# A change to a kernel

A Trainium2 kernel in raw Bass. Each change is traced through the code before it is run; then its result is given, and at the end why.

## The inputs

From the reference program:

~~~python
D_MODEL = 1024
BATCH = 1
SEQ = 512
DEPTH = 1
PLE_DIM = 256
D_MIX = D_MODEL
W_GRP = D_MIX // 4
N_HEADS_GRP = 4
HEAD_DIM = W_GRP // N_HEADS_GRP
GMLP_CHUNK = 128
RGLRU_CONV = 4
RGLRU_C = 8.0
HGRN_CHUNK = 64
POOL_WINDOWS = (2, 4, 8, 16)
D_FF = 2816
FFN_CONV = 3
EPS = 1e-6
COLS_A = 2 * W_GRP
COLS_B = 2 * W_GRP
COLS_C = 4 * W_GRP
COLS_D = W_GRP
OFF_B = COLS_A
OFF_C = OFF_B + COLS_B
OFF_D = OFF_C + COLS_C
D_PROJ = OFF_D + COLS_D
DEPTH_2 = 2
HEAD_DIM_2 = 64
ATTN_Q_HEADS = 8
ATTN_KV_HEADS = 2
ATTN_GROUP = ATTN_Q_HEADS // ATTN_KV_HEADS
ATTN_WIDTH = ATTN_Q_HEADS * HEAD_DIM_2
ATTN_KV_WIDTH = ATTN_KV_HEADS * HEAD_DIM_2
WINDOW = 128
ATTN_BLOCK = 128
RWKV_HEADS = 8
RWKV_WIDTH = RWKV_HEADS * HEAD_DIM_2
DECAY_LORA = 64
ICLR_LORA = 64
GATE_LORA = 128
RWKV_SIZES = (RWKV_WIDTH, RWKV_WIDTH, RWKV_WIDTH, DECAY_LORA, ICLR_LORA, GATE_LORA)
RWKV_COLS = sum(RWKV_SIZES)
RWKV_LN_EPS = 64e-5
RET_HEADS = 8
RET_WIDTH = RET_HEADS * HEAD_DIM_2
RET_CHUNK = 128
def setup_inputs(seed=0):
    out = dict(first_inputs(seed))
    for name, value in second_inputs(seed + 1).items():
        if name != "x":
            out[name + "_2"] = value
    return out
def setup_inputs(seed=0):
    import zlib
    import numpy as np
    out = dict(_drawn_inputs(seed))
    spreads = {}
    factors = {'a_ln_g': 8.0,
     'a_ln_b': 7.787,
     'b_ba': 8.0,
     'b_bx': 8.0,
     'c_norm_g': 5.286,
     'norm2_g': 2.71,
     'norm3_g': 26.327,
     'attn_q_norm_g_2': 8.0,
     'attn_k_norm_g_2': 8.0,
     'attn_sinks_2': 147.906,
     'rwkv_w2_2': 8.0,
     'rwkv_a0_2': 3.614,
     'rwkv_k_k_2': 7.183,
     'rwkv_k_a_2': 5.912,
     'rwkv_lnx_g_2': 6.065,
     'rwkv_lnx_b_2': 5.984,
     'norm2_g_2': 2.706}
    for name, (base, spread) in spreads.items():
        noise = np.random.default_rng([zlib.crc32(name.encode()), seed]).standard_normal(out[name].shape)
        drawn = base * np.exp(spread * noise) if base else spread * noise
        out[name] = jnp.asarray(drawn.astype(out[name].dtype))
    for name, factor in factors.items():
        out[name] = (out[name] * factor).astype(out[name].dtype)
    return out
~~~

## The kernel

This version passes the check below. Parts that the changes do not touch are left out, as marked.

~~~python
from contextlib import ExitStack
import numpy as np
import concourse.bass as bass
from concourse import mybir
F32, F32R, U32 = mybir.dt.float32, mybir.dt.float32r, mybir.dt.uint32
ACT, ALU = mybir.ActivationFunctionType, mybir.AluOpType
AX = mybir.AxisListType
P = 128
T = 512
NT = T // P
D = 1024
DC = D // P
LAYERS = 2
HD = 64
CH = 64
# ... lines 16 to 26 left out
V_MU, V_W0, V_A0, V_KK, V_KA, V_RK, V_LNG, V_LNB, V_GQ, V_GK, V_SINK = 0, 14, 18, 22, 26, 30, 34, 38, 42, 43, 44
# ... lines 28 to 30 left out
def shape_constants():
# ... lines 32 to 38 left out
    half = HD // 2
# ... lines 40 to 53 left out
    row, col = (i % CH)[:, None], np.arange(CH)[None, :]
# ... lines 55 to 58 left out
    lev = [(i[:, None] // (2 * m) == i[None, :] // (2 * m)) & (i[:, None] % (2 * m) < m) & (i[None, :] % (2 * m) >= m)
           for m in (1, 2, 4, 8, 16, 32, 64)]
    c["hgmask"] = np.stack(lev + [np.eye(P, dtype=bool)], 1).astype(np.uint32)
    t = np.arange(T)
    c["reset64"] = np.tile((t % CH != 0) * 1.0, (P, 1))
# ... lines 64 to 80 left out
def build(nc, dram, out):
    ctx = ExitStack()
    with ctx:
        at = [16512]
# ... lines 85 to 94 left out
        raw, _ = place("raw", (2, DC * P))
# ... lines 96 to 99 left out
        K = {}
# ... lines 101 to 118 left out
        at[0] = base
# ... lines 120 to 122 left out
        at[0] = base
        for name, shape in RETAT:
            K[name], _ = place(name, shape)
        at[0] = max(end, at[0])
# ... lines 127 to 130 left out
        y1_hi, _ = place("y1_hi", (4, T), F32R, offset=rw_at)
        y1_lo, _ = place("y1_lo", (4, T), F32R, offset=rw_at + C4)
# ... lines 133 to 142 left out
        rw = {}
# ... lines 144 to 153 left out
        at[0] = scratch
# ... lines 155 to 162 left out
        at[0] = mixer
        rt = {}
# ... lines 165 to 169 left out
        at[0] = mixer
# ... lines 171 to 174 left out
        at[0] = max(end_rt, at[0])
        an["k"], _ = place("an_k", (2, P + T))
        assert at[0] <= 229376, at[0]
        at[0] = mixer
# ... lines 179 to 182 left out
        bank = [ctx.enter_context(nc.psum_tensor(f"bank{s}", [P, T], F32)) for s in range(6)]
# ... lines 184 to 203 left out
        s2 = {n: sem("rw_" + n) for n in (
            "z", "lora_in", "wa", "sig", "kks", "L", "exp", "nrm_in", "nrm", "rn", "root", "kh", "ops", "tr", "tok",
            "sc", "scev", "g1", "tl", "y", "yi", "g", "xt", "gev", "w", "wev", "au", "auev", "tq", "tev", "qev", "dd", "y0", "st",
            "yo", "ysb", "ysum", "yc", "ysq", "yvar", "yroot", "gate", "done")}
        s3 = {n: sem("rt_" + n) for n in (
# ... lines 209 to 215 left out
        def mid(ap, n):
            return ap.unsqueeze(1).to_broadcast([ap.shape[0], n, ap.shape[1]])
        def r3(ap, k):
            return ap.rearrange("p (a b) -> p a b", a=k)
# ... lines 220 to 225 left out
        def _(sp):
            def load(pairs, names, I0, index=None, from_pair=0):
                def one(i):
                    for s in range(2):
# ... lines 230 to 233 left out
                        sp.dma_start(raw[:, s, 0:n], src[i + from_pair, s] if len(src.shape) == 4 else src[i + from_pair]).then_inc(raw_in[s], 16)
# ... lines 235 to 253 left out
            with sp.Fori(0, LAYERS) as l:
# ... lines 255 to 260 left out
                sp.wait_ge(s2["done"], l * NT + NT)
# ... lines 262 to 274 left out
        def _(pool):
            for s in range(2):
                pool.sem_inc(w_split[s], 1)
            def split_pair(widths, I):
                for s in range(2):
# ... lines 280 to 283 left out
                    nc.gpsimd.tensor_scalar(w_hi[:, s, 0:n], raw[:, s, 0:n], 1.0, 0.0, ALU.mult, ALU.add).then_inc(w_half[s], 1)
# ... lines 285 to 287 left out
                    nc.gpsimd.tensor_tensor(w_lo[:, s, 0:n], raw[:, s, 0:n], bits(w_hi[:, s, 0:n]),
                                            ALU.subtract).then_inc(w_split[s], 1)
# ... lines 290 to 308 left out
            pool.sem_inc(s1["kh"], 1)
# ... lines 310 to 340 left out
            tt(A[:, :, 16:], A[:, :, 16:], K["invcnt"][:], ALU.mult)
            pool.drain()
            tt(z[:, 12:14, :], A[:, :, 16:], z[:, 12:14, :], ALU.subtract)
# ... lines 344 to 346 left out
            I = ffn_split(B1_IN + X_OUT)
            split(PE_PAIRS, (DC, 2), I)
            with pool.Fori(0, LAYERS) as l:
# ... lines 350 to 355 stand in the diff
                        if lev == 1:
                            pool.wait_ge(s2["scev"], l * 16 + 4 * j + 2)
# ... lines 358 to 365 stand in the diff
                split(RET_PAIRS - 2 * NT + AT_PAIRS - 1, (DC, DC), I + 2 * NT + 1); I = I + RET_PAIRS + AT_PAIRS
                split(O_PAIRS, (DC, 4), I); I = I + O_PAIRS
                split(X_OUT, (DC, DC), I); I = I + X_OUT
                ffn_split(I)
        @block.tensor
        def _(pe):
# ... lines 372 to 374 left out
            def mm(o, a, b, first, last, shared=False):
                return nc.tensor.matmul(o, a, b, start=first, stop=last, skip_group_check=shared)
            def slot(s, I, a, chunks, early=False):
                hi, lo = a
# ... lines 379 to 471 left out
            def transposed(b, src):
# ... lines 473 to 476 left out
                last.then_inc(s1["vT"], 1)
# ... lines 478 to 504 left out
            for lev in range(8):
                pe.wait_ge(s1["qk"], lev + 1)
                for half in range(2):
# ... lines 508 to 511 left out
                    for p in range(2):
                        for tile in range(2):
                            for j in range(2):
                                sl = slice((2 * half + tile) * P, (2 * half + tile + 1) * P)
                                r = slice(p * HD, (p + 1) * HD)
                                kk, qq = (m1[("tc", "th")[lev % 2]], m1[("tb", "tg")[lev % 2]]) if lev < 7 else (m1["te"], z[:, 6:8, :])
# ... lines 518 to 521 left out
                if lev == 0:
                    pe.wait_ge(s1["z"], 7)
                    pe.wait_ge(s1["sig"], 1)
                    transposed(4, m1["th"])
                    pair(8)
                if lev == KH_LEV:
                    pe.wait_ge(s1["kh"], 1)
# ... lines 529 to 532 left out
                            last = nc.tensor.transpose(o, z[:, 8 + j, n * P:(n + 1) * P], K["ident"][:])
# ... lines 534 to 573 left out
            with pe.Fori(0, LAYERS) as l:
                I = B1_PAIRS + l * LAYER_PAIRS
                def after(name, j, k, per):
                    pe.wait_ge(s2[name], l * 4 * per + j * per + k)
                    pe.sem_inc(pe_turn, 1)
                def part(s, I, lo, hi):
                    for k in range(lo, hi):
# ... lines 581 to 588 left out
                        w, v, c = (w_hi, w_hi, w_lo)[k // DC], (xg_hi, xg_lo, xg_hi)[k // DC], k % DC
                        last = mm(acc[s][:], w[:, s, c * P:(c + 1) * P], v[:, c, :], k == 0, k == 3 * DC - 1, True)
                        if k == 2 * DC - 1:
                            last.then_inc(hi_done[s], 1)
# ... lines 593 to 603 stand in the diff
                def sums(j):
                    after("kks", j, 1, 1)
                    after("nrm_in", j, 1, 1)
                    head_sums(bank[0][:], rw["sq"][:])
# ... lines 608 to 611 left out
                def variance(j):
                    after("ysq", j, 1, 1)
                    head_sums(bank[3][:], rw["Lr"][:]).then_inc(s2["yvar"], 1)
                    mm(bank[4][:], K["g2"][:, j, :], z_rw[:, 13, :], True, True).then_inc(s2["gate"], 1)
                def rwkv_pair(j):
                    F = I + 2 * j
                    G, X, Y, AU, AW, SCB, SCK = (rw[k] for k in ("G", "X", "Y", "AU", "AW", "SCB", "SCK"))
# ... lines 619 to 625 left out
                    after("kh", j, 1, 1)
                    for n in range(NT):
                        nc.tensor.transpose(bank[0][:, n * P:(n + 1) * P], z_rw[:, 8 + j, n * P:(n + 1) * P], K["ident"][:])
                    for n in range(NT):
                        last = nc.tensor.transpose(bank[5][:, n * P:(n + 1) * P], rw["bon"][:, n * P:(n + 1) * P], K["ident"][:])
                    last.then_inc(s2["tr"], 1)
                    part(1, F, 12, 24)
                    after("ops", j, 1, 1)
                    for n in range(NT):
                        for p, c in both:
                            last = mm(bank[3 + p][half[c], n * P:(n + 1) * P], rw["eM"][half[p], chunk(n, c)],
                                      rw["AR"][half[p], n, :, half[c]], True, True)
# ... lines 638 to 652 stand in the diff
                        nonlocal done_passes
                        lo, hi = done_passes, done_passes + k
                        if lo < 24:
                            part(0, F + 1, lo, min(hi, 24))
                        if hi > 24:
                            part(1, F + 1, max(lo, 24) - 24, hi - 24)
                        done_passes = hi
# ... lines 660 to 707 stand in the diff
                        for p, c in both:
                            last = mm(bank[c][half[p], n * P:(n + 1) * P], AU[half[c], p, n, 0, :],
                                      SCB[half[c], p, n, 1:3, :].rearrange("p a b -> p (a b)"), True, True)
                    last.then_inc(s2["tq"], 1)
                    for n in range(NT):
                        for p, c in both:
                            mm(bank[2 + c][half[p], col(n)], SCB[half[c], p, n, 2, :], AU[half[c], p, n, 1, :], n == 0, False, True)
                    for n in range(NT):
                        for p, c in both:
# ... lines 717 to 722 stand in the diff
                    for n in range(NT):
                        for p, c in both:
# ... lines 725 to 731 stand in the diff
                        n, c = i // 2, i % 2
                        after("st", j, i, 7)
                        if i < 2 * NT - 1:
                            for p in range(2):
                                last = mm(bank[2 + c][half[p], col(n)], rw["T"][half[p], n, c, :], rw["S"][half[p], i, :], False, True, True)
                            last.then_inc(s2["dd"], 1)
                        for p in range(2):
                            last = mm(bank[4 + c][half[p], col(n)], rw["S"][half[p], i, :], rw["AR"][half[p], n, 1, half[c]], False, True, True)
                        if i < 2 * NT - 1:
                            fill(1)
# ... lines 742 to 764 left out
                for i in range(AT_PAIRS):
# ... lines 766 to 768 left out
                    if i > 0:
                        if i == 2:
                            after("done", 3, 1, 1)
                        pe.wait_ge(s4["sq"], AT_PAIRS * l + i)
# ... lines 773 to 780 left out
                pe.wait_ge(s4["sq"], AT_PAIRS * l + AT_PAIRS)
# ... lines 782 to 784 left out
                    last = nc.tensor.transpose(bank[5][:, n * P:(n + 1) * P], z_at[:, 5, n * P:(n + 1) * P], K["ident"][:])
                last.then_inc(s4["ss"], 1)
                pe.wait_ge(s4["root"], AT_PAIRS * l + 2)
                pe.sem_inc(pe_turn, 1)
                pe.wait_ge(s2["done"], l * NT + NT)
# ... lines 790 to 793 left out
                def after(sems, name, n, k=1, per=1):
                    pe.wait_ge(sems[name], (l * NT + n) * per + k)
                    pe.sem_inc(pe_turn, 1)
                def rotate(n):
                    after(s3, "rev", n)
                    mm(bank[0][:], K["swap"][:], tile_of(z_rt, 0, 4, n), True, True)
                    mm(bank[1][:], K["swap"][:], tile_of(z_rt, 4, 4, n), True, True).then_inc(s3["sw"], 1)
                    if n == 0:
                        pe.wait_ge(s4["root"], AT_PAIRS * l + AT_PAIRS)
                        pe.sem_inc(pe_turn, 1)
                    for j in range(4):
                        last = nc.tensor.transpose(bank[5][:, j * P:(j + 1) * P], z_rt[:, 12 + j, n * P:(n + 1) * P], K["ident"][:])
                    last.then_inc(s3["vT"], 1)
# ... lines 807 to 814 left out
                pe.wait_ge(s3["z"], l + 1)
                pe.sem_inc(pe_turn, 1)
                rotate(0)
                for n in range(NT):
# ... lines 819 to 829 left out
                    last.then_inc(s3["sc"], 1)
# ... lines 831 to 843 left out
                    last.then_inc(s3["o"], 1)
                    slot(0, F + 1, xg, full)
                    after(s3, "osb", n)
                    head_sums(bank[4][:], rt["sq"][:].rearrange("p a b -> p (a b)")).then_inc(s3["osum"], 1)
# ... lines 848 to 854 left out
                for n in range(NT):
                    F = I + 2 * n
                    slot(0, F, xg, full)
                    if n == 0:
                        pe.wait_ge(s3["done"], l * NT + NT)
# ... lines 860 to 881 left out
                pe.wait_ge(s4["done"], l * NT + NT)
# ... lines 883 to 891 left out
        def _(dve):
# ... lines 893 to 895 left out
            def tt(o, a, b, op=ALU.mult):
                return v.tensor_tensor(o, a, b, op)
            def done(s, I):
                dve.wait_ge(slot_done[s], I + 2)
            def splitted(hi, lo, src):
                v.tensor_copy(hi, src)
                dve.drain()
                return tt(lo, src, bits(hi), ALU.subtract)
# ... lines 904 to 910 left out
            def add_to_x(I0, rounds=None, final=False):
                def low_half(j):
                    dve.wait_ge(hi_ready, rounds + j + 1)
                    tt(sumsq[:], sumsq[:], bank[2 + j % 2][:], ALU.add)
                    tt(xg_lo[:, j, :], bank[j % 2][:], bits(xg_hi[:, j, :]), ALU.subtract).then_inc(xg_ready, 1)
                if rounds is not None:
                    v.memset(sumsq[:], 0.0)
                for j in range(DC):
                    done(j % 2, I0 + j // 2)
                    tt(x[:, j, :], x[:, j, :], acc[j % 2][:], ALU.add).then_inc(acc_free[j % 2], 1)
# ... lines 921 to 933 left out
            def hidden(j, gate, val, h=None):
# ... lines 935 to 937 left out
                splitted(hid_hi[:, j, :], hid_lo[:, j, :], h).then_inc(hid_ready, 1)
            def swiglu(I, pre0, rounds):
                for k, n in enumerate(PARTS):
                    with dve.Fori(0, n) as i:
# ... lines 942 to 944 left out
                        scaled(1, I + i, ffn["sq"][:]).then_inc(acc_free[1], 1)
# ... lines 946 to 955 left out
            dve.sem_inc(s3["rev"], 1)
# ... lines 957 to 959 left out
            for c in range(DC):
# ... lines 961 to 963 left out
                splitted(xg_hi[:, c, :], xg_lo[:, c, :], ffn["t"][:]).then_inc(xg_ready, 1)
# ... lines 965 to 971 left out
            def take(i, dst):
                for s in range(2):
                    scaled(s, i, dst[:, s, :]).then_inc(acc_free[s], 1)
                dve.drain()
                dve.sem_inc(s1["z"], 1)
# ... lines 977 to 980 left out
            def col(k):
                return vec[:, k:k + 1]
# ... lines 983 to 1002 left out
            tt(K["ws"][:], K["ws"][:], mid(K["causal"][:], 4)).then_inc(s1["wm"], 1)
# ... lines 1004 to 1024 left out
            dve.wait_ge(s1["sig"], 1)
# ... lines 1026 to 1087 left out
            def decays(lev):
                m, e = 1 << lev, m1[("ta", "tf")[lev % 2]]
                for j in range(2):
                    lj = lf[:, j, :].rearrange("p (b m) -> p b m", m=2 * m)
                    tt(e[:, j, :].rearrange("p (b m) -> p b m", m=2 * m), lj, lj[:, :, m - 1:m].to_broadcast([P, T // (2 * m), 2 * m]), ALU.subtract)
                dve.drain()
                v.scalar_tensor_tensor(e[:], e[:], -1.0, e[:], ALU.mult, ALU.min)
                dve.drain()
                dve.sem_inc(s1["ex"], 1)
# ... lines 1097 to 1104 left out
            def chosen(lev):
                for half in range(2):
                    dve.wait_ge(s1["sc"], 2 * lev + half + 1)
# ... lines 1108 to 1131 left out
            for lev in range(7):
# ... lines 1133 to 1135 left out
                if lev == 1:
                    dve.wait_ge(s1["vT"], 2)
# ... lines 1138 to 1167 left out
            for j in range(2):
                splitted(y_hi[:, 6 + j, :], y_lo[:, 6 + j, :], m1["tg"][:, j, :]).then_inc(y_ready, 1)
# ... lines 1170 to 1175 left out
            for j in range(2):
                splitted(y_hi[:, 4 + j, :], y_lo[:, 4 + j, :], m1["tb"][:, j, :]).then_inc(y_ready, 1)
# ... lines 1178 to 1230 left out
            def low_half(c, count):
                dve.wait_ge(hi_ready, 2 * DC + count)
                v.scalar_tensor_tensor(xg_lo[:, c, :], x[:, c, :], K["gains"][:, G_L, c:c + 1], bits(xg_hi[:, c, :]),
                                       ALU.mult, ALU.subtract).then_inc(xg_ready, 1)
# ... lines 1235 to 1257 left out
            with dve.Fori(0, LAYERS) as l:
# ... lines 1259 to 1270 left out
                def shifted(i, s, j):
# ... lines 1272 to 1275 left out
                    v.scalar_tensor_tensor(z_rw[:, j, :], dz, pcol(V_MU + j, 1), hz[:, s, 1:T + 1], ALU.mult, ALU.add)
                    dve.drain()
                def after(name, j, k, per):
                    dve.wait_ge(s2[name], l * 4 * per + j * per + k)
                def say(name, k=1):
                    dve.drain()
                    dve.sem_inc(s2[name], k)
                def in_chunks(ap):
                    return ap.rearrange("p (i t) -> p i t", t=CH)
                kk, sq, kp, ra, Lr, Dl, eM, bon = (rw[k][:] for k in ("kk", "sq", "kp", "a", "Lr", "Dl", "eM", "bon"))
                A_, R_ = rw["AR"][:, :, 0, :], rw["AR"][:, :, 1, :]
                def decays(j, step):
                    zr, zk = z_rw[:, j, :], z_rw[:, 4 + j, :]
# ... lines 1289 to 1298 stand in the diff
                        say("L")
                    elif step == 4:
                        v.tensor_scalar(kp, ra, -1.0, pcol(V_KA + j, 1), ALU.add, ALU.mult)
                        dve.drain()
                    elif step == 5:
                        v.scalar_tensor_tensor(kp, kp, 1.0, zk, ALU.add, ALU.mult)
                        dve.drain()
                    elif step == 6:
                        v.scalar_tensor_tensor(bon, zr, pcol(V_RK + j, 1), kp, ALU.mult, ALU.mult)
                        say("nrm_in")
                def centred(j):
                    after("ysum", j, 1, 1)
                    dve.sem_inc(dve_turn, 1)
                    v.scalar_tensor_tensor(z_rw[:, 4 + j, :], bank[2][:], -1.0 / HD, z_rw[:, 4 + j, :], ALU.mult, ALU.add)
                    say("yc")
                def gated(j):
                    zk = z_rw[:, 4 + j, :]
                    after("yroot", j, 1, 1)
                    dve.sem_inc(dve_turn, 1)
                    v.scalar_tensor_tensor(zk, zk, pcol(V_LNG + j, 1), Lr, ALU.mult, ALU.mult)
                    dve.drain()
# ... lines 1320 to 1328 stand in the diff
                    def take(s, k):
                        scaled(s, F + k, z_rt[:, 4 * j + 2 * k + s, :]).then_inc(acc_free[s], 1)
# ... lines 1331 to 1343 stand in the diff
                    tt(kp, kp, eM)
                    dve.drain()
# ... lines 1346 to 1353 stand in the diff
                    tt(Dl, ra, Dl)
                    tt(eM, ra, eM)
# ... lines 1356 to 1374 stand in the diff
                        say("scev")
                    for lev in range(1, 6):
                        for p in range(2):
# ... lines 1378 to 1393 stand in the diff
                    v.tensor_copy(rw["S"][:, 1, :], bank[2][:, 0:HD])
                    say("st")
                    after("tev", j, 1, 1)
                    for c in range(2):
                        rc = rw["AR"][:, :, 1, c * CH:(c + 1) * CH]
                        tt(rc, rc, r3(bank[c][:], NT)[:, :, 0:HD], ALU.add)
                    say("qev")
                    for i in range(1, 2 * NT - 1):
# ... lines 1402 to 1404 left out
                        v.scalar_tensor_tensor(rw["S"][:, i + 1, :], rw["S"][:, i, :], rw["pc"][:, n, c:c + 1],
                                               bank[2 + c][:, n * HD:(n + 1) * HD], ALU.mult, ALU.add)
# ... lines 1407 to 1434 left out
                def normalise_queries(i):
                    dve.wait_ge(s4["root"], AT_PAIRS * l + i + 1)
                    for c in (2 * i, 2 * i + 1):
                        v.scalar_tensor_tensor(z_at[:, c, :], z_at[:, c, :], pcol(V_GQ, 1), an["rs"][:, c, :], ALU.mult, ALU.mult)
                for i in range(AT_PAIRS):
                    for s in range(2):
# ... lines 1441 to 1446 stand in the diff
                            tt(an["sq"][:, c, :], z_at[:, c, :], z_at[:, c, :])
                    dve.drain()
                    dve.sem_inc(s4["sq"], 1)
# ... lines 1450 to 1465 left out
                dve.sem_inc(s3["z"], 1)
                def after(sems, name, n, k=1, per=1):
                    dve.wait_ge(sems[name], (l * NT + n) * per + k)
                def say(sems, name):
                    dve.drain()
                    dve.sem_inc(sems[name], 1)
# ... lines 1472 to 1487 left out
                for n in range(NT):
# ... lines 1489 to 1494 left out
                    dve.wait_ge(s4["root"], AT_PAIRS * l + AT_PAIRS)
# ... lines 1496 to 1568 left out
                with dve.Fori(0, DC) as j:
# ... lines 1570 to 1573 left out
                    splitted(hid_hi[:, j, :], hid_lo[:, j, :], ffn["h"][:]).then_inc(hid_ready, 1)
# ... lines 1575 to 1583 left out
        def _(act):
            def fn(o, i, f, **kw):
                return nc.scalar.activation(o, i, f, **kw)
            def rsqrt(o, sums, n, eps=None):
                if eps is None:
                    fn(o, sums, ACT.Ln)
                else:
                    fn(o, sums, ACT.Ln, scale=1.0 / n, bias=K["eps"][:, eps:eps + 1])
                act.drain()
                return fn(o, o, ACT.Exp, scale=-0.5)
            LOG_EXP, EXP_TANH, SIGMOID, SILU, GELU, SQRT = (
                "natural_log_exp_and_others", "exp_and_others", "sigmoid_and_others", "silu_and_others",
                "gelu_apprx_tanh_and_others", "sqrt_and_others")
            def table(name):
                nc.scalar.preload_act_table_set(name)
            def roots(count, load=True):
# ... lines 1600 to 1603 left out
                rsqrt(rstd[:], bank[5][:], D, 0).then_inc(root_ready, 1)
# ... lines 1605 to 1625 left out
            rsqrt(rstd[:], bank[5][:], D, 0).then_inc(root_ready, 1)
# ... lines 1627 to 1640 left out
            last.then_inc(s1["sig"], 1)
            table(GELU)
            act.wait_ge(s1["vT"], 1)
# ... lines 1644 to 1660 left out
            rsqrt(sml[:, 0:4], ag[:, :, 1], 1, 0).then_inc(s1["sqr"], 1)
# ... lines 1662 to 1670 left out
            fn(m1["tf"][:], m1["tf"][:], ACT.Ln, bias=1.0).then_inc(s1["sil"], 1)
# ... lines 1672 to 1675 left out
            for lev in range(7):
# ... lines 1677 to 1679 left out
                if lev == 0:
                    act.wait_ge(s1["vT"], 2)
# ... lines 1682 to 1718 left out
            for j in range(PE_PAIRS):
                act.wait_ge(h_pre, FFC + j + 1)
                fn(ffn["act"][:], ffn["t"][:], ACT.Sigmoid).then_inc(h_act, 1)
# ... lines 1722 to 1734 left out
            with act.Fori(0, LAYERS) as l:
                roots(2 * l + 5)
                table(SIGMOID)
# ... lines 1738 to 1740 left out
                fn(z_rw[:, 13, :], z_rw[:, 13, :], ACT.Sigmoid).then_inc(s2["lora_in"], 1)
                vec2 = K["vec2"]
                def after(name, j, k, per):
                    act.wait_ge(s2[name], l * 4 * per + j * per + k)
                    act.sem_inc(act_turn, 1)
                def vcol(k):
# ... lines 1747 to 1753 stand in the diff
                    fn(rw["sq"][:], z_rw[:, 4 + j, :], ACT.Square, scale=vcol(V_KK + j)).then_inc(s2["kks"], 1)
                def read_out(j):
                    after("yo", j, 1, 1)
                    y = z_rw[:, 4 + j, :].rearrange("p (n c t) -> p n c t", n=NT, c=2)
                    for c in range(2):
                        last = fn(y[:, :, c, :], r3(bank[4 + c][:, 0:T // 2], NT), ACT.Copy)
                    last.then_inc(s2["ysb"], 1)
                def spread(j):
                    after("yc", j, 1, 1)
                    fn(rw["Lr"][:], z_rw[:, 4 + j, :], ACT.Square).then_inc(s2["ysq"], 1)
                    after("yvar", j, 1, 1)
                    rsqrt(rw["Lr"][:], bank[3][:], HD, 1).then_inc(s2["yroot"], 1)
                def rwkv_pair(j):
                    if j > 0:
                        read_out(j - 1)
                    after("L", j, 1, 1)
                    fn(rw["AR"][:, :, 0, :], r3(rw["eM"][:], NT), ACT.Exp, scale=-DECAY)
                    fn(rw["Dl"][:], rw["Dl"][:], ACT.Exp, scale=-DECAY)
                    fn(rw["AR"][:, :, 1, :], r3(rw["Lr"][:], NT), ACT.Exp, scale=-DECAY)
# ... lines 1773 to 1790 stand in the diff
                            else:
                                after("g", j, 2 * (lev - 1) + p + 1, 10)
                            fn(rw["G"][:, p].rearrange("p n t -> p (n t)"), bank[3 + p][:, 0:T // 2], ACT.Copy).then_inc(s2["gev"], 1)
# ... lines 1794 to 1805 stand in the diff
                        last = fn(rw["T"][:, :, c, :], r3(bank[c][:], NT)[:, :, HD:P], ACT.Copy)
                    last.then_inc(s2["tev"], 1)
                    if j < 3:
# ... lines 1809 to 1812 left out
                sigmoids(0)
                table(LOG_EXP)
# ... lines 1815 to 1818 left out
                def gate_sigmoid(i):
                    act.wait_ge(o_gate, l * O_PAIRS + i + 1)
                    act.sem_inc(act_turn, 1)
                    fn(ffn["act"][:], ffn["t"][:], ACT.Sigmoid).then_inc(o_sig, 1)
# ... lines 1823 to 1831 left out
                for i in range(2):
                    root_of(i + 1, [(an["rs"][:, c, :], c) for c in (2 * i, 2 * i + 1)]).then_inc(s4["root"], 1)
                root_of(3, [(an["k"][:, 0, P:], 4)])
                fn(z_at[:, 5, :], bank[5][:], ACT.Copy).then_inc(s4["root"], 1)
                table(SILU)
                act.wait_ge(s3["z"], l + 1)
                act.sem_inc(act_turn, 1)
                def after(sems, name, n, k=1, per=1):
# ... lines 1840 to 1851 stand in the diff
                    rsqrt(rt["sq"][:], r3(bank[4][:], 4), HD, 0).then_inc(s3["root"], 1)
                    table(SIGMOID)
                    after(s4, "kn", n)
                    for kv in range(2):
                        r, q, at_n = slice(kv * HD, (kv + 1) * HD), slice((1 - kv) * HD, (2 - kv) * HD), slice(n * P + P, n * P + 2 * P)
                        last = fn(an["k"][q, kv, at_n], an["k"][r, kv, at_n], ACT.Copy)
                    last.then_inc(s4["kc"], 1)
                    gate_sigmoid(2 * n + 1)
                    table(SILU)
                table(EXP_TANH)
# ... lines 1862 to 1903 left out
def lay_out(a):
# ... lines 1905 to 1915 left out
    both = [c for j in range(FFC) for c in (j, FFC + j)]
    def ffn(name, up, down):
        pairs, at = slots(up, both), 0
# ... lines 1919 to 1938 left out
    for l in range(LAYERS):
        w = {k[:-2]: v[l] for k, v in a.items() if k.endswith("_2")}
        s = slots(w["w_in"]).reshape(-1, P, DC * P)
        def take(order):
            return s[np.asarray(order)].reshape(-1, 2, P, DC * P)
# ... lines 1944 to 1951 left out
        pairs, at = np.stack([gate, up], 1), 0
# ... lines 1953 to 1979 left out
~~~

## The check

Each version is built for the chip and then run in the instruction-level simulator with its race detector on. The run must end, and the outputs must be finite and agree with the reference within bounds. A version can fail by a data race, a semaphore race, a deadlock, NaN or inf, wrong values, a read of memory that it has not written, or a refusal by the build. The simulator fills memory that was never written with NaN and refuses most reads of bytes that still belong to an earlier tile.

## Change 1, to the kernel above

~~~diff
--- before.py
+++ after.py
@@ -350,6 +350,10 @@
                 I = B1_PAIRS + l * LAYER_PAIRS
                 split(RW_PAIRS + 1, (DC, DC), I); I = I + RW_PAIRS
                 tl = rw["SCB"][:].rearrange("p h n s t -> p (h n) s t")[:, :, 0, :]
+                def level_of(lev, to, frm, heads):
+                    lo, hi = heads
+                    nc.gpsimd.tensor_tensor(rw["TL"][to, lev % 2].rearrange("p h n t -> p (h n) t")[:, lo:hi, :], tl[frm, lo:hi, :],
+                                            K["lev"][frm, lev:lev + 1, :].to_broadcast([to.stop - to.start, hi - lo, CH]), ALU.mult)
                 for j in range(4):
                     split_pair((DC, DC), I + 2 * j + 1)
                     for lev in range(1, 6):
@@ -358,8 +362,14 @@
                         elif lev > 2:
                             pool.wait_ge(s2["y"], l * 40 + 10 * j + 2 * (lev - 2))
                         pool.sem_inc(pool_turn, 1)
-                        nc.gpsimd.tensor_tensor(rw["TL"][:, lev % 2].rearrange("p h n t -> p (h n) t"), tl,
-                                                K["lev"][:, lev:lev + 1, :].to_broadcast([P, 8, CH]), ALU.mult)
+                        if lev % 2:
+                            level_of(lev, slice(0, P), slice(0, P), (0, 8))
+                        else:
+                            level_of(lev, slice(0, P), slice(0, P), (0, 4))
+                            pool.drain()
+                            level_of(lev, slice(0, HD), slice(HD, P), (4, 8))
+                            pool.drain()
+                            level_of(lev, slice(HD, P), slice(0, HD), (4, 8))
                         pool.drain()
                         pool.sem_inc(s2["tl"], 1)
                     split_pair((DC, DC), I + 2 * j + 2)
@@ -593,11 +603,14 @@
                         if k == 3 * DC - 1:
                             last.then_inc(slot_done[s], 1)
                 both = [(0, 0), (1, 1), (0, 1), (1, 0)]
+                corners = [(0, 0), (0, 1), (1, 0), (1, 1)]
                 half = [slice(0, HD), slice(HD, P)]
                 def chunk(n, c):
                     return slice(n * P + c * CH, n * P + (c + 1) * CH)
                 def col(n):
                     return slice(n * CH, (n + 1) * CH)
+                def at_level(p, c, lev):
+                    return c if p == 0 or lev % 2 else 1 - c
                 def lora(j):
                     mm(bank[0][:], K["w2"][:, j, :], z_rw[:, 12, :], True, True)
                     mm(bank[5][:], K["a2"][:, j, :], z_rw[:, 12, :], True, True).then_inc(s2["wa"], 1)
@@ -638,15 +651,17 @@
                     last.then_inc(s2["sc"], 1)
                     for n in range(NT):
                         nc.tensor.transpose(bank[1][:, n * P:(n + 1) * P], rw["Dl"][:, n * P:(n + 1) * P], K["ident"][:])
-                    for n in range(NT):
-                        last = nc.tensor.transpose(bank[2][:, n * P:(n + 1) * P], rw["AR"][:, n, 0, :], K["ident"][:])
-                    last.then_inc(s2["tr"], 1)
                     after("tok", j, 1, 2)
                     for n in range(NT):
                         for p, c in both:
                             last = mm(bank[(5, 0)[p]][half[c], n * P:(n + 1) * P], rw["kp"][half[p], chunk(n, c)],
                                       rw["AR"][half[p], n, :, half[c]], True, True)
                     last.then_inc(s2["sc"], 1)
+                    if j > 0:
+                        after("done", j - 1, 1, 1)
+                    for n in range(NT):
+                        last = nc.tensor.transpose(bank[2][:, n * P:(n + 1) * P], rw["AR"][:, n, 0, :], K["ident"][:])
+                    last.then_inc(s2["tr"], 1)
                     part(0, F + 1, 0, 6)
                     done_passes = 6
                     def fill(k):
@@ -660,48 +675,47 @@
                     for lev in range(1, 6):
                         after("tl", j, lev, 5)
                         for p in range(2):
-                            if lev == 1 and p == 0:
-                                after("g1", j, 1, 1)
-                            elif lev > 1:
+                            if lev == 1:
+                                after("g1", j, p + 1, 2)
+                            else:
                                 after("xt", j, 2 * (lev - 2) + p + 1, 8)
                             if lev == 1 and p == 0:
                                 after("tok", j, 2, 2)
                             for n in range(NT):
                                 for c in range(2):
-                                    last = mm(bank[1 + p][half[c], col(n)], rw["TL"][half[c], lev % 2, p, n, :], X[half[c], p, n, :], True, True)
+                                    h = half[at_level(p, c, lev)]
+                                    last = mm(bank[1 + p][h, col(n)], rw["TL"][h, lev % 2, p, n, :], X[h, p, n, :], True, True)
                             last.then_inc(s2["y"], 1)
                         fill(3)
-                        for p in range(2):
-                            after("yi", j, 2 * (lev - 1) + p + 1, 10)
-                            if lev > 1:
-                                after("gev", j, 2 * (lev - 2) + p + 1, 10)
-                            for n in range(NT):
-                                for c in range(2):
-                                    last = mm(bank[3 + p][half[c], col(n)], Y[half[c], p, n, :], G[half[c], p, n, :], True, True)
-                            last.then_inc(s2["g"], 1)
+                        if lev == 2 and j < 3:
+                            after("wev", j, 1, 1)
+                            lora(j + 1)
+                        after("yi", j, 2 * lev, 10)
+                        if lev > 1:
+                            after("gev", j, 2 * (lev - 1), 10)
+                        for n in range(NT):
+                            for p, c in corners:
+                                h, to = half[at_level(p, c, lev)], half[at_level(p, c, lev + 1)]
+                                last = mm(bank[3 + p][to, col(n)], Y[h, p, n, :], G[h, p, n, :], True, True)
+                        last.then_inc(s2["g"], 2)
                         if lev == 1:
                             after("scev", j, 4, 4)
                             for n in range(NT):
-                                for p in range(2):
-                                    for c in range(2):
-                                        last = mm(bank[5][half[c], n * P + p * HD:n * P + (p + 1) * HD], SCK[half[c], p, n, 0, :],
-                                                  rw["tokV"][half[c], n, half[p]], True, True)
+                                for p, c in corners:
+                                    last = mm(bank[5][half[at_level(p, c, 6)], n * P + p * HD:n * P + (p + 1) * HD],
+                                              SCK[half[c], p, n, 0, :], rw["tokV"][half[c], n, half[p]], True, True)
                             last.then_inc(s2["w"], 1)
-                        elif lev == 2 and j < 3:
-                            after("wev", j, 1, 1)
-                            lora(j + 1)
                         fill(3)
                     if j < 3:
-                        after("sig", j + 1, 1, 1)
-                    else:
-                        after("wev", j, 1, 1)
-                    for p in range(2):
-                        after("gev", j, 9 + p, 10)
-                        for n in range(NT):
-                            for c in range(2):
-                                last = mm(bank[p][half[c], n * P:(n + 1) * P], G[half[c], p, n, :],
-                                          AW[half[c], n, p].rearrange("p a b -> p (a b)"), True, True)
-                        last.then_inc(s2["au"], 1)
+                        after("L", j + 1, 1, 1)
+                    after("wev", j, 1, 1)
+                    after("gev", j, 10, 10)
+                    for n in range(NT):
+                        for p, c in corners:
+                            h = half[at_level(p, c, 6)]
+                            last = mm(bank[p][half[c], n * P:(n + 1) * P], G[h, p, n, :],
+                                      AW[h, n, p].rearrange("p a b -> p (a b)"), True, True)
+                    last.then_inc(s2["au"], 1)
                     fill(3)
                     after("auev", j, 2, 2)
                     for n in range(NT):
@@ -717,6 +731,7 @@
                             last = mm(bank[2 + c][half[p], col(n)], rw["tokK"][half[c], n, half[p]], rw["tokV"][half[c], n, half[p]],
                                       False, True, True)
                     last.then_inc(s2["dd"], 1)
+                    fill(3)
                     for n in range(NT):
                         for p, c in both:
                             mm(bank[4 + c][half[p], col(n)], AU[half[c], p, n, 1, :], SCB[half[c], p, n, 1, :], n == 0, False, True)
@@ -725,7 +740,6 @@
                             last = mm(bank[4 + c][half[p], col(n)], rw["tokV"][half[c], n, half[p]], SCK[half[c], p, n, 1, :],
                                       False, False, True)
                     last.then_inc(s2["y0"], 1)
-                    fill(3)
                     after("qev", j, 1, 1)
                     after("y0", j, 1, 1)
                     for i in range(1, 2 * NT):
@@ -1289,10 +1303,10 @@
                     if step == 1:
                         after("sig", j, 1, 1)
                         dve.sem_inc(dve_turn, 1)
-                        v.tensor_tensor_scan(Lr, K["reset64"][:], kp, 0.0, ALU.mult, ALU.add)
+                        v.tensor_tensor_scan(Lr, K["reset64"][:], bank[0][:], 0.0, ALU.mult, ALU.add)
                         dve.drain()
                     elif step == 2:
-                        tt(eM, Lr, kp, ALU.subtract)
+                        tt(eM, Lr, bank[0][:], ALU.subtract)
                         dve.drain()
                     elif step == 3:
                         tt(in_chunks(Dl), in_chunks(Lr)[:, :, CH - 1:CH].to_broadcast([P, 8, CH]), in_chunks(Lr), ALU.subtract)
@@ -1320,9 +1334,10 @@
                     v.scalar_tensor_tensor(zk, zk, pcol(V_LNB + j, 1), z_rw[:, j, :], ALU.add, ALU.add)
                     dve.drain()
                     after("gate", j, 1, 1)
-                    tt(zk, zk, bank[4][:])
-                    dve.drain()
-                    splitted(y1_hi[:, j, :], y1_lo[:, j, :], zk)
+                    tt(bank[2][:], zk, bank[4][:])
+                def halves(j):
+                    dve.drain()
+                    splitted(y1_hi[:, j, :], y1_lo[:, j, :], bank[2][:])
                     say("done")
                 def rwkv_pair(j):
                     F = I + 2 * j
@@ -1331,13 +1346,12 @@
                     zr, zk, zv = z_rw[:, j, :], z_rw[:, 4 + j, :], z_rw[:, 8 + j, :]
                     after("nrm", j, 1, 1)
                     dve.sem_inc(dve_turn, 1)
-                    v.tensor_scalar(sq, bank[0][:], 1e-24, None, ALU.max)
+                    v.tensor_scalar(bank[0][:], bank[0][:], 1e-24, None, ALU.max)
                     say("rn")
                     if j > 0:
                         centred(j - 1)
                     after("exp", j, 1, 1)
                     tt(bon, kp, Dl)
-                    say("kh")
                     v.tensor_copy(rw["pc"][:], R_.rearrange("p n (c t) -> p n c t", c=2)[:, :, :, CH - 1])
                     dve.drain()
                     tt(R_, r3(zr, NT), R_)
@@ -1346,8 +1360,8 @@
                     tt(zr, bank[1][:], zv)
                     take(0, 0)
                     after("root", j, 1, 1)
-                    tt(kk, kk, sq)
-                    dve.drain()
+                    tt(kk, kk, bank[0][:])
+                    say("kh")
                     v.scalar_tensor_tensor(A_, r3(kk, NT), -1.0, A_, ALU.mult, ALU.mult)
                     tt(ra, ra, kk)
                     dve.drain()
@@ -1356,19 +1370,22 @@
                     if j > 0:
                         gated(j - 1)
                     say("ops")
-                    take(1, 0)
-                    n8 = rw["SCB"][:].rearrange("p h n s t -> p (h n) s t")[:, :, 0, :]
-                    g8, x8, ident8 = rw["G"][:].rearrange("p h n t -> p (h n) t"), rw["X"], mid(K["ident64"][:], 8)
+                    if j > 0:
+                        halves(j - 1)
                     after("sc", j, 1, 2)
                     for p in range(2):
                         tt(rw["SCB"][:, p, :, 0:2, :].rearrange("p n s t -> p n (s t)"), r3(bank[3 + p][:], NT), mid(K["rwmask"][:], NT))
                         say("scev")
-                    tt(g8, n8, mid(K["lev"][:, 0, :], 8))
-                    dve.drain()
-                    tt(g8, g8, ident8, ALU.add)
-                    dve.drain()
-                    v.transpose(rw["X"][:].rearrange("p h n t -> p (h n t)"), rw["G"][:].rearrange("p h n t -> p (h n t)"))
-                    say("g1")
+                    raw = [r3(bank[3 + p][:], NT)[:, :, 0:CH] for p in range(2)]
+                    for p in range(2):
+                        tt(raw[p], raw[p], mid(K["lev"][:, 0, :], NT))
+                    dve.drain()
+                    for p in range(2):
+                        tt(rw["G"][:, p], raw[p], mid(K["ident64"][:], NT), ALU.add)
+                    dve.drain()
+                    for p in range(2):
+                        v.transpose(rw["X"][:, p].rearrange("p n t -> p (n t)"), rw["G"][:, p].rearrange("p n t -> p (n t)"))
+                        say("g1")
                     after("sc", j, 2, 2)
                     for p in range(2):
                         tt(rw["SCK"][:, p].rearrange("p n s t -> p n (s t)"), r3(bank[(5, 0)[p]][:], NT), mid(K["rwmask"][:], NT))
@@ -1378,16 +1395,19 @@
                             after("y", j, 2 * (lev - 1) + p + 1, 10)
                             tt(rw["Y"][:, p], r3(bank[1 + p][:, 0:T // 2], NT), mid(K["ident64"][:], NT), ALU.add)
                             say("yi")
+                        if lev == 1:
+                            take(1, 0)
+                        if lev > 2 and j < 3:
+                            decays(j + 1, 2 * lev - 4)
                         if lev < 5:
                             for p in range(2):
                                 after("g", j, 2 * (lev - 1) + p + 1, 10)
                                 dve.sem_inc(dve_turn, 1)
                                 v.transpose(rw["X"][:, p].rearrange("p n t -> p (n t)"), bank[3 + p][:, 0:T // 2])
                                 say("xt")
-                        if lev > 2 and j < 3:
-                            decays(j + 1, 2 * lev - 5)
-                            decays(j + 1, 2 * lev - 4)
-                    after("au", j, 2, 2)
+                        if 1 < lev < 5 and j < 3:
+                            decays(j + 1, 2 * lev - 3)
+                    after("au", j, 1, 1)
                     v.tensor_copy(rw["AU"][:, 1].rearrange("p n s t -> p (n s t)"), bank[1][:])
                     say("auev")
                     after("dd", j, 1, 7)
@@ -1441,6 +1461,7 @@
                         scaled(s, I + i, z_at[:, 2 * i + s, :]).then_inc(acc_free[s], 1)
                     if i == 0:
                         gated(3)
+                        halves(3)
                     dve.drain()
                     for c in (2 * i, 2 * i + 1):
                         if c < 5:
@@ -1747,7 +1768,7 @@
                     return vec2[:, k:k + 1]
                 def sigmoids(j):
                     after("wa", j, 1, 1)
-                    fn(rw["kp"][:], bank[0][:], ACT.Sigmoid, bias=vcol(V_W0 + j))
+                    fn(bank[0][:], bank[0][:], ACT.Sigmoid, bias=vcol(V_W0 + j))
                     fn(rw["a"][:], bank[5][:], ACT.Sigmoid, bias=vcol(V_A0 + j)).then_inc(s2["sig"], 1)
                 def keys(j):
                     fn(rw["kk"][:], z_rw[:, 4 + j, :], ACT.Identity, scale=vcol(V_KK + j))
@@ -1773,18 +1794,24 @@
                     act.drain()
                     fn(rw["eM"][:], rw["Lr"][:], ACT.Exp, scale=DECAY).then_inc(s2["exp"], 1)
                     after("rn", j, 1, 1)
-                    rsqrt(rw["sq"][:], rw["sq"][:], 1).then_inc(s2["root"], 1)
+                    rsqrt(bank[0][:], bank[0][:], 1).then_inc(s2["root"], 1)
                     if j > 0:
                         spread(j - 1)
                     after("tr", j, 1, 2)
                     fn(rw["tokV"][:].rearrange("p n e -> p (n e)"), bank[0][:], ACT.Copy)
                     fn(rw["tokK"][:].rearrange("p n e -> p (n e)"), bank[5][:], ACT.Copy).then_inc(s2["tok"], 1)
                     after("tr", j, 2, 2)
-                    fn(rw["AW"][:].rearrange("p n h s e -> p (n h) s e")[:, :, 0, :], r3(bank[2][:], 8), ACT.Copy)
+                    fn(rw["AW"][:, :, 0, 0, :], r3(bank[2][:], NT)[:, :, 0:HD], ACT.Copy)
+                    for c in range(2):
+                        fn(rw["AW"][(1 - c) * HD:(2 - c) * HD, :, 1, 0, :], r3(bank[2][c * HD:(c + 1) * HD, :], NT)[:, :, HD:P], ACT.Copy)
                     for p in range(2):
                         last = fn(rw["SCB"][:, p, :, 2, :], r3(bank[1][:], NT)[:, :, p * HD:(p + 1) * HD], ACT.Copy)
                     last.then_inc(s2["tok"], 1)
+                    if j < 3:
+                        table(SIGMOID)
                     for lev in range(1, 6):
+                        if lev == 2 and j < 3:
+                            sigmoids(j + 1)
                         for p in range(2):
                             if lev < 5:
                                 after("xt", j, 2 * (lev - 1) + p + 1, 8)
@@ -1794,12 +1821,9 @@
                         if lev == 1:
                             after("w", j, 1, 1)
                             fn(rw["AW"][:].rearrange("p n h s e -> p (n h) s e")[:, :, 1, :], r3(bank[5][:], 8), ACT.Copy).then_inc(s2["wev"], 1)
-                            if j < 3:
-                                table(SIGMOID)
                         elif lev == 2 and j < 3:
-                            sigmoids(j + 1)
                             table(LOG_EXP)
-                    after("au", j, 1, 2)
+                    after("au", j, 1, 1)
                     fn(rw["AU"][:, 0].rearrange("p n s t -> p (n s t)"), bank[0][:], ACT.Copy).then_inc(s2["auev"], 1)
                     after("tq", j, 1, 1)
                     for c in range(2):
@@ -1840,12 +1864,12 @@
                     act.wait_ge(sems[name], (l * NT + n) * per + k)
                     act.sem_inc(act_turn, 1)
                 for n in range(NT):
+                    after(s3, "vT", n)
+                    fn(rt["vt"][:], bank[5][:], ACT.Copy).then_inc(s3["vt"], 1)
                     if n > 0:
                         after(s3, "done", n - 1)
                     fn(rt["gs"][:], tile_of(z_rt, 8, 4, n), ACT.Silu).then_inc(s3["silu"], 1)
                     table(SIGMOID)
-                    after(s3, "vT", n)
-                    fn(rt["vt"][:], bank[5][:], ACT.Copy).then_inc(s3["vt"], 1)
                     gate_sigmoid(2 * n)
                     table(LOG_EXP)
                     after(s3, "osum", n)
~~~

### Trace

1. Hunks in order.
 - Pool: `level_of` writes TL; on even levels heads 4..8 swap partition halves.
 - PE: adds `corners` and `at_level`. The AR transpose into bank 2 moves after the second `sc`, behind `done` of j-1. `g1` becomes two per pair, `g` is raised by 2 once, and outputs are placed by `at_level`. `lora(j+1)` moves before the level-2 `g`. `au` is raised once. `fill(3)` moves.
 - DVE: sigmoid output is read from bank 0, `gated` writes bank 2, `halves` is new, rn/root live in bank 0, `kh` is later, `raw` is masked in banks 3/4, `decays` steps move.
 - ACT: `sigmoids` writes bank 0 in place, rsqrt runs in bank 0, AW is split, tables move, and `vT` moves ahead of silu in retention.

2. Pool legality. `level_of(lev, slice(0,HD), slice(HD,P), (4,8))` reads tl and `K["lev"]` both from partitions 64..127 and writes TL 0..63. The inputs share a quadrant; only the output differs. GpSimd core k owns 16 partitions for ordinary compute, but the operands' start partitions are separate fields. ACT already copies `an["k"][q]` from `[r]` in passing code. For Pool the Trainium skill gives no rule against it. The drains between the calls order them, and the written regions are disjoint.

3. TL layout. `p h n t -> p (h n) t` makes heads 4..8 equal p=1. At even lev, TL for p=1 chunk c sits in half 1-c, and `at_level(1,c,even)` = 1-c. They match. Is the old TL buffer free? The Pool waits `y` = 10j+2(lev-2), the end of lev-2's y matmuls, which read the same lev%2 buffer. For lev 1 and 2 the wait is `scev`, and the previous pair's levels 4 and 5 were over before its `au`. tl itself comes from SCB slot 0; levels read SCB only, and `g8` no longer does.

4. Level recursion, p=1. At lev 1, h=c: X (from `v.transpose` of G) is at half c, y goes to bank 2 half c, Y at c. `g`: lhsT=Y[h], rhs=G[h], output to half `at_level(1,c,2)`=1-c. DVE transposes bank 4 into X and ACT copies it into G, so both sit at 1-c for lev 2, with TL at 1-c. At lev 5, `to` = at_level(1,c,6) = 1-c. For `au`, G[h] and AW[h] with h=1-c for p=1. AW slot 0 for p=1 is written at `(1-c)*HD` from bank 2 half c, columns HD:P. AW slot 1 comes from bank 5, whose output is `half[at_level(p,c,6)]`. These agree. Output goes to bank p half[c], so AU stays at c.

5. DVE transpose only does 32×32 blocks. X from G is blockwise, and X is used as rhs with TL as lhsT; this pattern is unchanged. Splitting by p leaves the blocks aligned: each p has 4*64=256 columns, a multiple of 32.

6. `g1`: DVE says it twice per pair; PE waits `after("g1", j, p+1, 2)` → 4l·2+2j+p+1. The ACT `gev` at lev 1 reads `bank[3+p]` after `g`. But does `g1` order the readers of banks 3/4? DVE's `raw` writes banks 3,4 in place; PE's first `g` waits `yi` 2, which follows `g1` on DVE. Ordered. ACT does not touch banks 3/4 before then in this pair.

7. `raw` reads the scores after SCB is taken with `say("scev")`, which drains. scev counts: two, then two for SCK, giving 4 as before. `tt(raw[p], raw[p], ...)` has one PSUM input and an fp32 output, which is legal. Does anyone write bank 3/4 after `scev` 2? The `tok` 1 scores go to banks 5 and 0. Nothing else.

8. Counts of `g`: PE raises 2 per level, 10 per pair; DVE and ACT wait for 2(lev-1)+p+1 and are met by the same increment. `gev` before `g`: `after("gev", j, 2*(lev-1), 10)`, so both readers from ACT. DVE's transposes of banks 3/4 raise `xt`; PE has passed `xt` 2(lev-2)+2 at this level's y. Closed. At `yi`, 2*lev. `au` per=1: PE raises 1, DVE waits `after("au", j, 1, 1)`, ACT the same.

9. Bank 0 lifetimes. ACT `sigmoids(j+1)` now writes bank 0 and DVE reads it at steps 1 and 2. PE writes lora into bank 0 at lev 2 after `wev` 1. Bank 0 was last read as the score for p=1 (`bank[(5,0)[p]]`); PE passed `scev` 4 at lev 1. Bank 5 was read by ACT into AW, covered by `wev`. Next writer of bank 0 is `au`: PE waits `L` of j+1, said after step 3; step 2 read bank 0 earlier in program order. Step 3 is run at `decays(j+1, 2*lev-3)`.

10. Schedule of steps. lev 2: 1. lev 3: 2 then 3. lev 4: 4 then 5. lev 5: 6 (the trailing call needs lev<5). All six are covered. Step 4 uses kp, formerly the decay sigmoid's buffer; kp for pair j was read by PE scores under `tok` 1, and PE raised `sc` 2, which DVE awaited. Step 6 writes bon; its transpose into bank 5 was over at `tr` 1. Step 2 writes eM, PE's stationary operand for `sc` 1. Step 3 writes Dl, whose transposes precede `sc` 2. Step 1 writes Lr, read by `gated(j-1)` earlier on DVE. Closed.

11. Does step 1 or lev 2 deadlock? DVE, after `xt` at lev 2, waits `sig` of j+1. ACT does sigmoids(j+1) at the top of lev 2, waiting `wa`. PE issues lora after lev 2's y, which needs `xt` 2 and `tl` 2, then `wev`. ACT raised `wev` at the end of lev 1. PE's `g` of lev 2 needs `yi` 4 from DVE and `gev` 2, where ACT's lev-1 body gives `gev` 1,2 before sigmoids. ACT's lev-2 `gev` comes after `wa`, which PE supplies before waiting on anything of lev 2's `gev`. No cycle. `L` of j+1 at lev 3 precedes `au`. Fine.

12. Bank 2 and `done`. `gated(j-1)` writes bank 2 and `halves` reads it twice, then `done`. PE's AR transpose into bank 2 waits `after("done", j-1, 1, 1)`. Before: `gated` waits `gate`, then writes bank 2, earlier read by `centred` (ysum). Is bank 2 touched by PE between? Bank 2 for `dd` was consumed in pair j-1. PE's wait on `done` follows the `sc` 2 matmuls; DVE's `halves` precedes `after("sc", j, 1, 2)`, needing `gate` from `variance`, which PE issues in the omitted lines or before `ops`. The old `gated` waited for the same `gate` before `ops`, so the order is unchanged.
 In `halves`, `tensor_copy` reads PSUM, and the subtract takes one PSUM input. Bank 4 is read by `gated` before `ops`; PE's `sc` 1 writes it after `ops`.

13. `gated(3)`/`halves(3)` at AT_PAIRS i==0 use bank 2, while PE runs attention. PE waits `done` 3 at i == 2; bank 2 users before that lie in omitted lines. PE's root sums at i=1 use an unseen bank; `root_of(i + 1, [(..., c)])` reads bank c. On PE the `i == 2` wait for `done` 3 is where c reaches 2: at i=1, `s4["sq"]` count 1 serves c in (0,1); at i=2, c in (2,3). The wait stands before bank 2 is written.

14. Bank 0 as rn. DVE maxes bank 0 in place after `nrm`, says `rn`; ACT rsqrts in place, `root`; DVE reads bank 0 into kk, drains, says `kh`. PE writes bank 0 (z_rw 8+j transposes) after `kh`. `kh` moved late for exactly this reader. The transposed `bon` is written earlier and drained. The `zr` product reads bank 1 before. Does ACT's `spread` wait cause a cycle? `spread(j-1)` needs `yc`, from `centred` before `exp`; fine.

15. Removed waits: `take(1,0)` moved to lev 1; slot 1's PE part 12..24 follows `kh`, and the next `part(1, F+1)` starts when done_passes passes 24. Passes: 6, then each `fill(3)`: lev 1 gives 9, 12; lev 5 ends at 36. Slot 1 begins at 24, after lev 3's fills, and DVE's lev-1 take precedes it. Moving the last `fill(3)` keeps the total.

16. Retention: ACT waits `vT` before `done` n-1. PE's rotate(n) for n>0 transposes into bank 5 then raises `vT`; `vt` is overwritten at n while PE of n-1 reads it in `o`. Is `vt` last read before `vT` n? ACT at n-1 passed `osum`, which PE raises after `s3["o"]`. Read order is closed by PE in-order completion. `rotate(n)` waits `rev`, not ACT's silu. The `s4["root"]` waits are unchanged.

17. Tables: SIGMOID is loaded before lev 1; Copy is in every set, and sigmoids run at lev 2 top, then LOG_EXP after lev 2. The rsqrt needs are later.

18. Weighing. No step leaves a fault. The riskiest access is bank 2 in `gated`/`halves`, closed by PE's `after("done", j - 1, 1, 1)`; next is the cross-half TL write. Forecast: it passes.

Verdict before the run: it passes the check (chance of passing: 70 in 100).

### Result

The version failed with a data race.

~~~text
PsumBankConflict: PSUM bank conflict (core 0): PE WRITE(bank5) and the earlier PE WRITE(bank5) both use PSUM bank 7, partitions 64-95, and nothing orders them: the earlier instruction is PE instruction #3134 and engine PE is only synchronized with PE instructions through #3113. PSUM collision: two Tensor Engine matmuls from different row tiles (stationary operands at SBUF partitions 64 and 0, tiling mode 64x64) write the same PSUM bank quadrant (partitions 64-127 and 64-127) without ordering. The PE array runs different row tiles of one tiling mode concurrently; on trn2 this is NRT error 1004 (PSUM_COLLISION) at 4 or more fp32 columns per matmul and silently wrong sums at 1-2 columns.
Prior Instruction I-3924 :  PE Matmult out=[dt.float32@bank5_set+32768:[[512, 64], [1, 64]]] in=[dt.float32@rw_tokV_125_set+32768:[[512, 64], [1, 64]], dt.float32@rw_SCK_129_set+65536:[[1024, 64], [1, 64]]] start_tensor_calc=True stop_tensor_calc=True tile_size=(64, 64) tile_position=(64, 64) 
Current Instruction I-3925 :  PE Matmult out=[dt.float32@bank5_set+32832:[[512, 64], [1, 64]]] in=[dt.float32@rw_tokV_125_set+64:[[512, 64], [1, 64]], dt.float32@rw_SCK_129_set+512:[[1024, 64], [1, 64]]] start_tensor_calc=True stop_tensor_calc=True tile_size=(64, 64) tile_position=(0, 64) 
~~~

## Trying a fix

The message reports two PE matmuls unordered on `bank5`, partitions 64-127: the earlier from stationary partition 64, tile position (64, 64), the later from partition 0, position (0, 64). In the level-1 `w` group, `SCK[half[c], p, n, 0, :]` fixes the row tile as c, while the output half is now `at_level(p, c, 6)`. Corner (0, 1) goes from row 64 to half 1 and corner (1, 0) from row 0 to half 1, with no wait between. Disjoint columns do not help. The new output half set this off.

Each p needs its own bank. Bank 0 is free from `scev` 4 until `lora(j + 1)` or `au`, both behind `wev`, so p=1 can go there and ACT can read both banks. The `g` and `au` groups already separate p by bank.

~~~diff
--- before.py
+++ after.py
@@ -703,5 +703,5 @@
                             for n in range(NT):
                                 for p, c in corners:
-                                    last = mm(bank[5][half[at_level(p, c, 6)], n * P + p * HD:n * P + (p + 1) * HD],
+                                    last = mm(bank[(5, 0)[p]][half[at_level(p, c, 6)], n * P + p * HD:n * P + (p + 1) * HD],
                                               SCK[half[c], p, n, 0, :], rw["tokV"][half[c], n, half[p]], True, True)
                             last.then_inc(s2["w"], 1)
@@ -1821,5 +1821,7 @@
                         if lev == 1:
                             after("w", j, 1, 1)
-                            fn(rw["AW"][:].rearrange("p n h s e -> p (n h) s e")[:, :, 1, :], r3(bank[5][:], 8), ACT.Copy).then_inc(s2["wev"], 1)
+                            for p in range(2):
+                                last = fn(rw["AW"][:, :, p, 1, :], r3(bank[(5, 0)[p]][:], NT)[:, :, p * HD:(p + 1) * HD], ACT.Copy)
+                            last.then_inc(s2["wev"], 1)
                         elif lev == 2 and j < 3:
                             table(LOG_EXP)
~~~

With one p per bank, each 64-partition half of banks 5 and 0 receives `w` from one row tile only. The earlier scores in both banks were read before `scev` 4, and the next writers wait for `wev`, which the second ACT copy raises once. Columns, counts and space stay as they were. The remaining risk is a second fault that this stop hid, in the later levels, attention or the retention reorder of `vt`; a pass is likelier than not. Chance of passing: 72 in 100.

The patched version passed the check.

The run confirms that separating `w` by p cures the collision; the patched version was not run on a chip. "Each p needs its own bank" is too strong: a semaphore wait on the earlier matmuls at each change from one p to the other, within each `n` and from one `n` to the next, would also order them. The patch adds no wait, since `lora(j + 1)` and `au` already waited for `wev`; it adds one ACT copy. The passing run shows no second fault.

## Why change 1 failed

The deciding rule is on the Trainium skill's PSUM page: different row tiles of one tiling mode must not write one bank and quadrant without synchronisation, and PE queue order is not enough. Before the change the output was `half[c]`, the operand's own half, so each quadrant had a single row tile. A chip would meet the fault: each matmul writes 64 fp32 columns, and the page reports error 1004 from 4 columns upward.

The trace in hindsight. Step 4 stopped short. It noted that bank 5's "output is `half[at_level(p,c,6)]`. These agree", and so tested only whether values land where AW expects them. It did not ask whether neighbouring matmuls on the PE queue may share a bank.

Listing (row half, output half, bank) over the four `corners` would have shown two row tiles per quadrant of bank 5. For `g` and `au` the same list is clean, because `bank[3 + p]` and `bank[p]` hold one p each.

Step 18's "No step leaves a fault" inherits the omission. Step 6's "ACT does not touch banks 3/4 before then in this pair" is false for `j > 0`: `read_out(j - 1)` reads bank 4 and `spread(j - 1)` reads bank 3. Both reads come before `yroot`, which `gated(j - 1)` awaits before `ops`, so they race with nothing here. Step 2 tied core k to 16 partitions without counting from the operand's start partition; the drains between the `level_of` calls are what close that hazard.

To carry over. When a change moves a matmul's operand rows, output partitions or bank, tabulate row tile, output quadrants and bank for the matmuls around it. Check that no bank quadrant is written from two row tiles of one tiling mode, even at disjoint columns, unless a wait or an explicit drain orders the later write after the earlier one has completed.
